# A change to a kernel

A Trainium2 kernel in raw Bass. Each change is traced through the code before it is run; then its result is given, and at the end why.

## The inputs

From the reference program:

~~~python
D_MODEL = 1024
BATCH = 1
SEQ = 1024
DEPTH = 1
CHUNK = 64
CONV_WIDTH = 3
CONV_DIM = D_MODEL // 2
CONV_GROUPS = 8
RET_HEADS = 4
RET_DIM = D_MODEL - CONV_DIM
RET_HEAD_DIM = RET_DIM // RET_HEADS
MIX_DIM = CONV_DIM + RET_DIM
IN_DIM = 3 * CONV_DIM + 4 * RET_DIM
D_FF = 4 * D_MODEL
ROPE_BASE = 10000.0
DECAY_OFFSET = 5.0
EPS = 1e-6
N_MOD = 6
A_HEADS = 8
A_HEAD_DIM = 64
A_WIDTH = A_HEADS * A_HEAD_DIM
IDX_HEADS = 4
IDX_DIM = 64
TOPK_MAX = 256
B_HEADS = 8
B_NOPE_DIM = 64
B_ROPE_DIM = 32
B_QK_DIM = B_NOPE_DIM + B_ROPE_DIM
B_V_DIM = 64
B_WIDTH = B_HEADS * B_V_DIM
Q_LORA = 256
KV_LORA = 128
ROPE_THETA = 10000.0
REL_BUCKETS = 32
REL_MAX_DIST = 128
N_BRANCHES = 2
D_FF_2 = 4 * D_MODEL
Q_BLOCK = 128
NEG_INF = -1e30
IN_SIZES = (A_WIDTH, A_HEAD_DIM, A_HEAD_DIM, IDX_HEADS * IDX_DIM, IDX_DIM, IDX_HEADS,
            Q_LORA, KV_LORA, B_ROPE_DIM, N_BRANCHES * D_MODEL)
D_IN = sum(IN_SIZES)
_drawn_inputs = setup_inputs
def setup_inputs(seed=0):
    out = dict(first_inputs(seed))
    for name, value in second_inputs(seed + 1).items():
        if name != "x":
            out[name + "_2"] = value
    return out
def setup_inputs(seed=0):
    import zlib
    import numpy as np
    out = dict(_drawn_inputs(seed))
    spreads = {}
    factors = {'b_ada': 2.948,
     'g_post_mix': 2.99,
     'g_pre_mlp': 3.041,
     'g_post_mlp': 3.231,
     'attn_norm_g_2': 6.442,
     'b_gate_2': 8.0,
     'q_latent_norm_g_2': 8.0,
     'kv_latent_norm_g_2': 8.0,
     'mlp_norm_g_2': 9.009,
     'final_norm_g_2': 7.423}
    for name, (base, spread) in spreads.items():
        noise = np.random.default_rng([zlib.crc32(name.encode()), seed]).standard_normal(out[name].shape)
        drawn = base * np.exp(spread * noise) if base else spread * noise
        out[name] = __import__('jax').numpy.asarray(drawn.astype(out[name].dtype))
    for name, factor in factors.items():
        out[name] = (out[name] * factor).astype(out[name].dtype)
    return out
~~~

## The kernel

This version passes the check below. Parts that the changes do not touch are left out, as marked.

~~~python
from contextlib import ExitStack
import numpy as np
import concourse.bass as bass
from concourse import mybir
F32 = mybir.dt.float32
F32R = mybir.dt.float32r
BF16 = mybir.dt.bfloat16
I32 = mybir.dt.int32
ALU = mybir.AluOpType
ACT = mybir.ActivationFunctionType
AX = mybir.AxisListType.X
P = 128
S = 1024
D = 1024
KC = D // P
NB = S // P
HALF = 512
DFF = 4 * D
EPS = 1e-6
RET_HEADS, RET_DIM, CHUNK = 4, 128, 64
CONV = 4
A_HEADS, A_DIM = 8, 64
IDX_HEADS, TOPK = 4, 256
B_HEADS, B_NOPE, B_ROPE, B_QK, B_V = 8, 64, 32, 96, 64
# ... lines 25 to 36 left out
    at, n = {}, 0
    for name, k in VEC_A + VEC_B:
        at[name] = n
        n += k
    return at
VCOL = vec_columns()
# ... lines 43 to 56 left out
    half = RET_DIM // 2
    inv = np.float32(10000.0) ** (-(np.arange(half, dtype=np.float32)) / np.float32(half))
    parts["inv1"] = np.tile(inv, 2)[:, None]
# ... lines 60 to 89 left out
    at, n = {}, 0
    for name, a in parts.items():
        at[name] = (n, a.shape[1])
        n += a.shape[1]
    return at, np.concatenate([np.asarray(a, np.float32) for a in parts.values()], axis=1).astype(np.float32)
CONST_AT, CONST = constants()
MAGIC = 1.5 * 2.0 ** 23
PI = float(np.nextafter(np.float32(np.pi), np.float32(0)))
TWO_PI = [6.28125, float(np.float32(0.0019350051879882812)), 2 * np.pi - 6.28125 - float(np.float32(0.0019350051879882812))]
GAMMA_BLOCK = [float((1.0 - 2.0 ** (-5.0 - h)) ** P) for h in range(RET_HEADS)]
def build(nc, x, positions, w_ada, w_in, w_out, w_fc1, w_fc2, positions_2, w_in_2, w_uq_2, w_ukv_2,
          w_branch_a_2, w_branch_b_2, w_out_2, w_ff1_2, w_ff2_2, rel_bias_2, vec, const, out):
    ctx = ExitStack()
    with ctx:
        def sem(name):
            return ctx.enter_context(nc.semaphore(name))
# ... lines 106 to 109 left out
        def place(name, words, dt=F32, at=None):
            n = words * 2 if dt == BF16 else words
            start = taken[0] if at is None else at
            t = nc.alloc_sbuf_tensor_at(name, [P, n], dt, offset=base + 4 * start)
            if at is None:
                taken[0] += words
            return t
        X0 = taken[0]
        X = place("X", KC * S)
        H0 = taken[0]
        H = place("H", KC * S, F32R)
        L0 = taken[0]
        L = place("L", KC * S, F32R)
        Y0 = taken[0]
        Y = place("Y", KC * S)
        RAW = [place(f"RAW{j}", 1024) for j in range(2)]
        WHI = [place(f"WHI{j}", 1024, F32R) for j in range(2)]
        WLO = [place(f"WLO{j}", 1024, F32R) for j in range(2)]
        IDN = place("IDN", P)
        SC = place("SC", 16)
        IDB = place("IDB", P // 2, BF16)
        TRB = place("TRB", P // 2, BF16)
        VEC = place("VEC", 144)
        MOD = place("MOD", 48)
        MODA = place("MODA", 40)
        SS = place("SS", 8)
# ... lines 136 to 141 stand in the diff
        assert WKW >= 13312, WKW
        def region(name, start, words, dt=F32):
            return place(name, words, dt, at=start)
        def chunk(t, k, n=1, rows=slice(0, P)):
# ... lines 146 to 154 stand in the diff
        CT = region("CT", K0 + 6152, S)
        SQ = [region("SQ0", K0 + 12304, S), region("SQ1", K0 + 7176, S)]
        ROT_C = region("ROT_C", K0 + 8200, S)
        ROT_S = region("ROT_S", K0 + 9224, S)
        DEC = region("DEC", K0 + 10248, 1028)
        ACC = region("ACC", K0 + 11280, S)
# ... lines 161 to 181 left out
        REACH = region("REACH", Y0 + 7664, 8)
# ... lines 183 to 185 left out
        RSUM = region("RSUM", Y0 + 7608, 8)
# ... lines 187 to 194 left out
        WUQ = region("WUQ", K0 + 10240, 2 * S)
        WUKV = region("WUKV", K0 + 12288, S)
# ... lines 197 to 204 left out
        AQH = region("AQH", K0 + 8192, 4 * S, F32R)
        QS = region("QS", H0, 8 * S, F32R)
# ... lines 207 to 220 left out
        DLT = region("DLT", K0 + 13464, 8)
# ... lines 222 to 229 left out
        XG = region("XG", Y0, 8 * S)
        OT = [region(f"OT{j}", K0 + 1024 * j, S) for j in range(4)]
        PS = ctx.enter_context(nc.psum_tensor("PS", [P, 8 * HALF], F32))
        def bank(b, n=1, rows=slice(0, P)):
            return PS[rows, b * HALF:(b + n) * HALF]
# ... lines 235 to 246 stand in the diff
        s_zero = sem("zero_ready")
        s_w = sem("weight_split")
        s_mm = sem("product_done")
        s_eva = sem("psum_read_by_act")
        s_evv = sem("psum_read_by_dve")
        s_vt = sem("vectors_transposed")
# ... lines 253 to 258 stand in the diff
        s_ss = sem("row_sums_of_squares")
        s_std = sem("root_of_mean_square")
        s_rs = sem("reciprocal_root")
        s_bc = sem("reciprocal_root_spread")
        s_yn, s_xn = sem("branch_normed"), sem("residual_added")
        a_yn, a_xn, a_sq, a_acc, a_ss, a_std, a_rs, a_bc, a_h32, a_hi, a_nlo = [sem(f"first_half_{n}") for n in [
            "branch_normed", "residual_added", "squares", "squares_added", "row_sums", "root", "reciprocal_root",
            "reciprocal_root_spread", "normed_scaled", "high_part", "low_part"]]
        s_h32 = sem("normed_scaled")
        s_hi = sem("activation_high_part")
        s_lo = sem("activation_low_part")
        s_nlo = sem("normed_low_part")
        s_dve = sem("dve_own")
# ... lines 272 to 275 left out
        s_red = sem("angles_reduced")
        s_sin = sem("sines")
# ... lines 278 to 310 left out
        eps = SC[:, 1:2]
        inv1, inv2 = SC[:, 2:3], SC[:, 3:4]
# ... lines 313 to 317 left out
        def w_tile(w, r0, kc, c0, nc_):
            return w[r0:r0 + kc * P, c0:c0 + nc_].rearrange("(k p) n -> p k n", p=P)
        def k_n(t, kc, n):
            return t[:, 0:kc * n].rearrange("p (k n) -> p k n", k=kc)
        W_IN = []
        for j in range(CONV):
            W_IN += [("xin", j, j * P), ("c", j, 1024 + j * P), ("b", j, 512 + j * P)]
# ... lines 325 to 332 stand in the diff
        for w, (kind, _, _) in enumerate(W_IN):
            OWNER[w] = "act" if kind in ("xin", "v", "g") else "dve"
        W_OUT0 = len(W_IN)
# ... lines 336 to 343 left out
        GROUPS = DFF // 512
        class Counts:
            def __init__(self, w, act, dve, f32, hi, lo, nlo):
                self.w, self.act, self.dve, self.f32, self.hi, self.lo, self.nlo = w, act, dve, f32, hi, lo, nlo
        M1 = Counts(MLP1, sum(v == "act" for v in OWNER.values()), sum(v == "dve" for v in OWNER.values()),
                    2 * KC, 3 * KC, KC, 2 * KC)
        assert M1.w % 2 == 0
# ... lines 351 to 360 stand in the diff
        Z0 = MLP1 + 8 * GROUPS
        Z_TILES = [("iw", IW), ("iq", IQ), ("iq", IQ + P), ("akik", AK), ("avkr", AV)]
# ... lines 363 to 380 left out
        def half(t, k, e):
            return t[:, k * S + e * HALF:k * S + (e + 1) * HALF]
        Z_LO = M1.lo + 4 * GROUPS
        UPS = 17
        ATT = [(b, 2 * c + e) for c in range(4) for b in range(NB) for e in range(2)]
# ... lines 386 to 390 left out
        def _(sp):
# ... lines 392 to 396 left out
            sp.dma_start(STG[:, 2 * P:3 * P], const[:, tri:tri + P]).then_inc(s_const, 16)
            sp.dma_start(ROT_S[:, :].bitcast(I32), positions.partition_broadcast(P)).then_inc(s_rot, 16)
# ... lines 399 to 426 stand in the diff
            for w in range(2, len(W_IN)):
                load_w(w, w_tile(w_in, 0, KC, W_IN[w][2], P), KC, P)
                for _ in range(ADA_PER_TILE):
                    if w >= 3 and n < ADA_STEPS:
# ... lines 431 to 437 left out
            def mlp_loads(m, up, down):
                down_v = down.rearrange("(g k p) n -> g p k n", k=4, p=P)
                def group(g):
                    for i in range(8):
                        w = 8 * g + (m.w + i)
                        sp.wait_ge(s_w, w - 1)
                        if i < 4:
                            src = up.rearrange("(k p) n -> p k n", p=P)[:, :, bass.ds(512 * g + i * P, P)]
# ... lines 446 to 525 left out
        def _(pool):
            def split(j, w, loads, n=1024, free=True):
                pool.wait_ge(s_raw[j], 16 * loads)
                if free:
                    pool.wait_ge(s_mm, w - 1)
                nc.gpsimd.tensor_add(WHI[j][:, 0:n], RAW[j][:, 0:n], ZERO[:, 0:1].to_broadcast([P, n])).then_inc(s_whi, 1)
                pool.wait_ge(s_whi, w + 1)
# ... lines 533 to 552 stand in the diff
                            pool.wait_ge(a_acc, KC * u + k)
                        other = ZERO[:, 0:1].to_broadcast([P, HALF]) if k == 0 else half(ACC, 0, e)
                        nc.gpsimd.tensor_add(half(ACC, 0, e), half(SQ[k % 2], 0, e), other
                                             ).then_inc(a_acc if e == 0 else s_acc[1], 1)
            def halves_low(v, first):
                for e in range(2):
                    for k in range(KC):
                        pool.wait_ge(*((a_hi, KC * v + k + 1) if e == 0 else (s_hi, first + k + 1)))
# ... lines 561 to 571 stand in the diff
                        split(i % 2, 8 * g + (m.w + i), 4 * g + loads(m.w + i))
                        if first and i == 1 and before is not None:
                            before()
                group(0, True)
                with pool.Fori(1, GROUPS) as g:
# ... lines 577 to 590 stand in the diff
                        a = SCORE_AT[b] + P * b
# ... lines 592 to 594 left out
            for w in range(BR0, MLP2):
                split(w % 2, w, loads(w))
                if w == BR0 + 1:
                    pool.wait_ge(s_tpd, 1)
                    for c in range(4):
                        hi = chunk(AQH, c)
                        nc.gpsimd.tensor_add(hi, chunk(AQP, c), ZERO[:, 0:1].to_broadcast([P, S])).then_inc(s_aqh, 1)
                    pool.wait_ge(s_aqh, 4)
                    for tiles, i0, i1, moved in ((48, 0, 48, s_aq), (64, 48, 64, s_aq2)):
                        pool.wait_ge(s_lg, tiles)
                        piece = lambda t, e: t[64 * e:64 * e + 64, :].rearrange("p (i n) -> p i n", n=64)[:, i0:i1]
                        to = QS[:, :].rearrange("p (i e n) -> p i e n", e=2, n=64)[:, i0:i1]
# ... lines 607 to 614 left out
        def _(pe):
            mm = nc.tensor.matmul
            def transpose(dst, src, n=P):
                return nc.tensor.transpose(dst, src, ident[0:n, 0:n])
# ... lines 619 to 632 left out
            def sums(r, acc, b):
                for t in range(NB):
                    last = mm(bank(b)[:, t:t + 1], acc[:, t * P:(t + 1) * P], ones, start=True, stop=True)
                last.then_inc(s_ss, 1)
            def spread(r, b):
                pe.wait_ge(s_rs, r + 1)
                for t in range(NB):
                    last = mm(bank(b, 2)[:, t * P:(t + 1) * P], RS[:, t:t + 1].to_broadcast([P, P]), ident,
                              start=True, stop=True)
                last.then_inc(s_bc, 1)
            pe.wait_ge(s_const, 80)
            transpose(bank(7)[:, 0:NVA], STG[0:NVA, 0:P], NVA)
# ... lines 645 to 670 stand in the diff
                    pe.wait_ge(s_r_og, h)
# ... lines 672 to 708 left out
            def first_pair(v, w, nlo):
                for e in range(2):
                    for j in range(2):
                        if e == 0:
                            pe.wait_ge(s_w, w + j + 1)
                        hi, lo = k_n(WHI[j], KC, P), k_n(WLO[j], KC, P)
                        for k in range(KC):
                            if j == 0:
                                pe.wait_ge(*((a_nlo, KC * v + k + 1) if e == 0 else (s_nlo, nlo + k + 1)))
                            for n, (wt, a) in enumerate(((hi, H), (hi, L), (lo, H))):
                                last = mm(bank(4 * j + e), wt[:, k, :], half(a, k, e),
                                          start=(k == 0 and n == 0), stop=(k == KC - 1 and n == 2))
                        if e == 1:
# ... lines 722 to 728 stand in the diff
                    ada(ADA_SUMMED_AFTER[w])
# ... lines 730 to 746 left out
            def halves_norm(u, r, squares):
                for e in range(2):
# ... lines 749 to 756 left out
                    last.then_inc(a_bc if e == 0 else s_bc, 1)
            def mlp_products(m, acts, hidden, first_of, between=None):
                (act_hi, act_lo), (hid_hi, hid_lo) = acts, hidden
                pe.wait_ge(s_eva, m.act)
                pe.wait_ge(s_evv, m.dve)
# ... lines 762 to 768 stand in the diff
                        if i < 2:
                            if not first:
                                pe.wait_ge(s_evv, 4 * g + (m.dve + i - 1))
                        elif i < 6:
# ... lines 773 to 776 left out
                        if i < 4:
                            hi, lo = k_n(WHI[i % 2], KC, P), k_n(WLO[i % 2], KC, P)
# ... lines 779 to 807 left out
            def index_scores():
# ... lines 809 to 813 left out
                for b in range(2, NB):
                    w = P * (b + 1)
                    for h in range(IDX_HEADS):
# ... lines 817 to 822 left out
                        for c in range(0, w, HALF):
                            n = min(HALF, w - c)
                            last = mm(bank(2 + 4 * (m % 2), 2)[:, c:c + n], IQB[rows, q0:q0 + P], IKB[rows, c:c + n],
                                      start=True, stop=True)
                        last.then_inc(s_ixp, 1)
# ... lines 828 to 834 stand in the diff
                    index_scores()
                if i == LATENT_SUMS:
                    for n in range(2):
# ... lines 838 to 841 left out
                        last.then_inc(s_ss, 1)
# ... lines 843 to 993 left out
            for t in range(NB):
                if t == 3:
                    pe.wait_ge(*added(7 * KC - 1))
                    sums(12, ACC, 4)
                    pe.wait_ge(s_std, 13)
                final_t(t)
        @block.scalar
        def _(act):
            A = nc.scalar.activation
            def copy_out(w, dst, fn=ACT.Copy, **kw):
# ... lines 1004 to 1027 stand in the diff
                        act.wait_ge(*((a_h32, KC * v + k + 1) if e == 0 else (s_h32, first + k + 1)))
# ... lines 1029 to 1035 stand in the diff
                        act.wait_ge(*reads(w - 2))
                    copy_out(w, CX[:, :])
                elif kind == "v":
                    copy_out(w, R_VT[:, :])
                elif kind == "g":
# ... lines 1041 to 1044 left out
                    A(R_VTOK[:, :], bank(2, 2), ACT.Copy).then_inc(s_r_vtok, 1)
                    act.wait_ge(s_r_kT, h + 1)
                    act.wait_ge(s_dec, 16)
                    A(R_KTOK[:, :], bank(6, 2), ACT.Copy, scale=DEC[:, 1024 + h:1025 + h]).then_inc(s_r_ktok, 1)
                    if h == RET_HEADS - 1:
                        act.wait_ge(s_mm, W_OUT0)
                        for k in range(4):
# ... lines 1052 to 1058 stand in the diff
                    act.wait_ge(s_ret_y, RET_HEADS)
                A(chunk(H, k), chunk(Y, k), ACT.Copy).then_inc(s_hi, 1)
            def square(n, src):
                act.wait_ge(*added(n - 2))
                A(sq_buffer(n)[:, :], src, ACT.Square).then_inc(s_sq, 1)
            for i in range(8):
# ... lines 1065 to 1067 left out
                act.wait_ge(s_mm, w + 1)
                square(KC + i, bank(w_bank(w), 2))
                copy_out(w, chunk(Y, i))
            def halves(u, r, n, first_x, first):
                def squares(e, k):
                    act.wait_ge(*((a_xn, KC * u + k + 1) if e == 0 else (s_xn, first_x + k + 1)))
                    if k >= 2:
# ... lines 1075 to 1081 stand in the diff
                for k in range(KC):
                    squares(0, k)
                for k in range(KC):
# ... lines 1085 to 1091 stand in the diff
                def group(g, first):
                    for i in range(4):
                        act.wait_ge(s_mm, 8 * g + (m.w + i + 1))
                        if not (first and i < 2):
                            act.wait_ge(s_h32, 4 * g + (m.f32 + i - 1))
                        A(RL[i % 2][:, :], bank(4 * (i % 2), 2), ACT.Relu).then_inc(s_eva, 1)
                        act.wait_ge(s_eva, 4 * g + (m.act + i + 1))
                        A(chunk(hid_hi, i), RL[i % 2][:, :], ACT.Square).then_inc(s_hi, 1)
# ... lines 1100 to 1205 left out
            for n in range(128 + 4):
                if n < 128:
# ... lines 1208 to 1213 left out
                    A(PB[n % 2][:, 0:w], bank(2 * (n % 2), 2)[:, 0:w], ACT.Exp, bias=NMX[:, n % 2:n % 2 + 1],
                      accum_out=RSUM[:, n % 4:n % 4 + 1]).then_inc(s_exp, 1)
# ... lines 1216 to 1222 left out
            for k in range(KC):
                A(chunk(H, k), chunk(YA, k) if k < 4 else chunk(YB, k - 4), ACT.Copy).then_inc(s_hi, 1)
            act.wait_ge(s_mm, OUT0)
            for k in range(KC):
                act.wait_ge(s_evv, reads(BR0 + 2 * (k // 2) + 1)[1])
                A(chunk(H, k), chunk(Y, k), ACT.Copy).then_inc(s_hi, 1)
            for i in range(8):
                act.wait_ge(*reads(OUT0 + i))
                square(5 * KC + i, chunk(X, i))
# ... lines 1232 to 1238 stand in the diff
                act.wait_ge(s_x2, k // 2 + 1)
                square(6 * KC + k, chunk(X, k))
            root(12, 4)
            for t in range(0, NB, 2):
                act.wait_ge(s_ft, t + 1)
                act.wait_ge(s_rs, 13)
# ... lines 1245 to 1248 left out
        def _(dve):
            V = nc.vector
            own = [0]
            def link(ins):
                own[0] += 1
                ins.then_inc(s_dve, 1)
                dve.wait_ge(s_dve, own[0])
            def recip(r):
                dve.wait_ge(s_std, r + 1)
                V.reciprocal(RS[:, :], SS[:, :]).then_inc(s_rs, 1)
            def low(src, k, first):
                dve.wait_ge(s_hi, first + k + 1)
                V.tensor_sub(chunk(L, k), src, chunk(H, k).bitcast(F32)).then_inc(s_lo, 1)
            def reduce_angle(t, tmp, inv):
                link(V.tensor_scalar(t, t, inv, None, ALU.mult))
                link(V.tensor_scalar(tmp, t, 1.0 / (2 * np.pi), MAGIC, ALU.mult, ALU.add))
                link(V.tensor_scalar(tmp, tmp, MAGIC, None, ALU.subtract))
                for c in TWO_PI:
# ... lines 1267 to 1312 stand in the diff
                link(V.tensor_tensor(MOD[:, 8 * g:8 * g + 8], bank(6)[:, 8 * g:8 * g + 8], VEC[:, n:n + 8], ALU.add))
# ... lines 1314 to 1323 stand in the diff
                    c32, chi, clo = (KC * v, KC * v, KC * v) if e == 0 else (n32, first, KC * i)
                    dve.wait_ge(*ready[e])
                    for k in range(KC):
                        if shift:
                            if k:
                                dve.wait_ge(scaled, c32 + k)
                            link(V.tensor_tensor(half(ACC, 0, e), half(X, k, e), bank(b + e), ALU.mult))
                        if k >= 2:
                            dve.wait_ge(high, chi + k - 1)
                            dve.wait_ge(low_part, clo + k - 1)
                        if shift:
                            V.tensor_scalar(half(SQ[k % 2], 0, e), half(ACC, 0, e), scale(k), shift(k), ALU.mult,
                                            ALU.add).then_inc(scaled, 1)
                        else:
                            V.scalar_tensor_tensor(half(SQ[k % 2], 0, e), half(X, k, e), scale(k), bank(b + e), ALU.mult,
# ... lines 1339 to 1346 stand in the diff
                src = bank(w_bank(w), 2)
                dve.wait_ge(s_mm, w + 1)
                V.scalar_tensor_tensor(R_T[:, :], src, scale, ROT_C[:, :], ALU.mult, ALU.mult).then_inc(s_rt, 1)
                for lo in (0, 64):
                    hi = 64 - lo
# ... lines 1352 to 1362 left out
            def ret_finish(h):
                dve.wait_ge(s_r_o, h + 1)
                dve.wait_ge(*reads(12 + 4 * h + 3))
                dve.wait_ge(s_r_sq, h + 1)
# ... lines 1367 to 1373 stand in the diff
            for w, (kind, h, _) in enumerate(W_IN):
                if kind == "c":
                    dve.wait_ge(s_mm, w + 1)
                    dve.wait_ge(*reads(w - 1))
                    V.tensor_tensor(CU[:, 2:S + 2], bank(w_bank(w), 2), CX[:, :], ALU.mult).then_inc(s_evv, 1)
# ... lines 1379 to 1412 left out
                for _ in range(ADA_PER_TILE):
                    if n_ada < ADA_STEPS:
# ... lines 1415 to 1421 stand in the diff
                    V.scalar_tensor_tensor(MODA[:, 16:24], MOD[:, 32:40], 1.0, gains("g_pre_mlp"), ALU.add, ALU.mult)
                    V.tensor_tensor(MODA[:, 24:32], MOD[:, 40:48], gains("g_post_mlp"), ALU.mult).then_inc(s_mod, 1)
# ... lines 1424 to 1433 left out
            def residual_and_norm(u, r, gain, first_x, scale, shift, n32, first, i):
                def half_recip(e):
                    dve.wait_ge(*((a_std, u + 1) if e == 0 else (s_std, r + 2)))
# ... lines 1437 to 1443 stand in the diff
                    for k in range(KC + 1):
                        if k < KC:
                            if k >= 2:
                                dve.wait_ge(total, n0 + k - 1)
                            V.tensor_tensor(half([CT, FT][k % 2], 0, e), half(Y, k, e), bank(2 + e), ALU.mult).then_inc(normed, 1)
                        if k:
                            dve.wait_ge(normed, n0 + k)
                            x = half(X, k - 1, e)
                            V.scalar_tensor_tensor(x, half([CT, FT][(k - 1) % 2], 0, e), gain(k - 1), x,
# ... lines 1453 to 1459 stand in the diff
                              lambda k: MOD[:, 24 + k:25 + k], KC, 2 * KC, 1)
            def mlp_dve(m, acc, hid_hi, hid_lo, squares, between=None, at_last=None):
                def group(g, first, last):
                    for i in range(4):
                        dve.wait_ge(s_eva, 4 * g + (m.act + i + 1))
                        if not (first and i == 0):
                            dve.wait_ge(s_lo, 4 * g + (m.lo + i))
# ... lines 1467 to 1526 left out
            def count(op):
                for b in selecting:
                    own[0] += 1
                    V.tensor_scalar(mask(b), scores(b), CAND[:, b - 2:b - 1].bitcast(F32), 0.0, op, ALU.add,
                                    accum_out=REACH[:, b - 2:b - 1]).then_inc(s_dve, 1)
                dve.wait_ge(s_dve, own[0])
            def latent_squares():
                dve.wait_ge(*reads(Z0 + Z_GATE - 1))
                link(V.tensor_mul(RT[0][:, :], chunk(CQB, 0), chunk(CQB, 0)))
                link(V.tensor_mul(RT[1][:, :], chunk(CQB, 1), chunk(CQB, 1)))
# ... lines 1537 to 1548 stand in the diff
            link(V.memset(KEY[:, :], 0))
# ... lines 1550 to 1714 left out
~~~

## The check

Each version is built for the chip and then run in the instruction-level simulator with its race detector on. The run must end, and the outputs must be finite and agree with the reference within bounds. A version can fail by a data race, a semaphore race, a deadlock, NaN or inf, wrong values, a read of memory that it has not written, or a refusal by the build. The simulator fills memory that was never written with NaN and refuses most reads of bytes that still belong to an earlier tile.

## Change 1, to the kernel above

~~~diff
--- before.py
+++ after.py
@@ -136,6 +136,7 @@
         RS = place("RS", 8)
         SILC = place("SILC", 8)
         ZERO = place("ZERO", 8)
+        SSQ = place("SSQ", 8)
         K0 = taken[0]
         WKW = arena_words - K0 - 16
         WK = place("WK", WKW)
@@ -146,9 +147,9 @@
             return t[rows, k * S:(k + n) * S]
         XT = region("XT", Y0, 8192)
         ADA = [region(f"ADA{j}", K0 + 1024 * j, S) for j in range(4)]
-        ADA_H = region("ADA_H", H0, KC * S)
-        ADA_L = region("ADA_L", L0, 4 * S)
-        MSUM = [region(f"MSUM{j}", a, S) for j, a in enumerate([L0 + 4096, L0 + 5120, Y0 + 4096, Y0 + 5120])]
+        ADA_FIRST = [region(f"ADA_FIRST{j}", H0 + S * j if j < 8 else K0 + S * (j - 8), S) for j in range(12)]
+        XN = region("XN", L0, KC * S)
+        MSUM = [region(f"MSUM{j}", a, S) for j, a in enumerate([K0 + 5120, Y0 + 4096, Y0 + 5120])]
         STG = region("STG", K0 + 4096, 3 * P)
         CX = region("CX", K0 + 4096, S)
         CU = region("CU", K0 + 5120, S + 2)
@@ -235,12 +236,14 @@
         xs = nc.dram_tensor("x_scratch", [P, KC * S], F32).ap()
         gs = nc.dram_tensor("gate_scratch", [16, P, S], F32).ap()
         s_const = sem("const_in")
-        s_x = [sem(f"x_in{j}") for j in range(2)]
+        s_x = [sem(f"x_in{j}") for j in range(4)]
         s_dec = sem("decays_in")
         s_rot = sem("rotation_tables")
         s_raw = [sem(f"raw_in{j}") for j in range(2)]
         s_ada_in = [sem(f"ada_in{j}") for j in range(4)]
-        s_ada_first = [sem(f"ada_first_in{j}") for j in range(4)]
+        s_ada_first = [sem(f"ada_first_in{j}") for j in range(12)]
+        s_scale = sem("scale_chunk_multiplied")
+        s_gm = sem("first_modulations_ready")
         s_msum = sem("modulation_weights_added")
         s_ada = sem("modulation_group_summed")
         s_whi = sem("weight_high_part")
@@ -253,6 +256,8 @@
         s_vec = sem("vectors_ready")
         s_silc = sem("silu_of_c")
         s_xt = sem("x_transposed")
+        s_xsq = sem("x_squared")
+        s_xs0, s_xnt, s_xnc = sem("x_normed"), sem("normed_x_transposed"), sem("normed_x_copied")
         s_xc = sem("x_copied")
         s_sq = sem("squares")
         s_acc = [sem("squares_added_by_dve"), sem("squares_added_by_pool")]
@@ -325,8 +330,8 @@
         for h in range(RET_HEADS):
             W_IN += [(n, h, 1536 + 512 * i + h * P) for i, n in enumerate(["q", "k", "v", "g"])]
         ADA_GROUPS = (1, 0, 2, 3, 4, 5)
-        ADA_STEPS = KC * len(ADA_GROUPS)
-        ADA_EARLY = 2 * KC
+        ADA_STEPS = KC * (len(ADA_GROUPS) - 1)
+        ADA_EARLY = KC
         ADA_PER_TILE = 3
         ADA_SUMMED_AFTER = {4: 2, 7: 3, 9: 4, 12: 5}
         OWNER = {}
@@ -351,10 +356,10 @@
         def sq_buffer(n):
             return (RL if n // KC in SQUARES_IN_MLP else SQ)[n % 2]
         SQUARES_IN_MLP = (3, 5, 6)
-        SQUARES_BY_POOL = (0, 2, 4)
+        SQUARES_BY_POOL = (2, 4)
         def added(n):
             by_pool = n // KC in SQUARES_BY_POOL
-            return s_acc[by_pool], sum((v // KC in SQUARES_BY_POOL) == by_pool for v in range(n + 1))
+            return s_acc[by_pool], sum((v // KC in SQUARES_BY_POOL) == by_pool for v in range(KC, n + 1))
         for g in range(GROUPS):
             for i in range(8):
                 OWNER[MLP1 + 8 * g + i] = "act" if i < 4 else "dve"
@@ -399,28 +404,33 @@
             sp.dma_start(TAB[0:BUCKETS, :], rel_bias_2).then_inc(s_tab, 16)
             c = CONST_AT["rep"][0]
             sp.dma_start(REP[:, :], const[:, c:c + P]).then_inc(s_tab, 16)
-            for j in range(2):
-                sp.dma_start(XT[:, :].rearrange("p (b d) -> p b d", b=NB)[:, :, j * HALF:(j + 1) * HALF],
-                             x.rearrange("(b p) d -> p b d", p=P)[:, :, j * HALF:(j + 1) * HALF]).then_inc(s_x[j], 16)
+            for j in range(4):
+                sp.dma_start(XT[:, :].rearrange("p (b d) -> p b d", b=NB)[:, 2 * j:2 * j + 2, :],
+                             x.rearrange("(b p) d -> p b d", p=P)[:, 2 * j:2 * j + 2, :]).then_inc(s_x[j], 16)
             def load_ada(n):
                 sp.wait_ge(s_msum, n - 3)
-                k, c = n % KC, D * ADA_GROUPS[n // KC]
+                k, c = n % KC, D * ADA_GROUPS[n // KC + 1]
                 sp.dma_start(ADA[n % 4][:, :], w_ada[k * P:(k + 1) * P, c:c + D]).then_inc(s_ada_in[n % 4], 16)
             def load_w(w, src, kc, n):
                 if w >= 2:
                     sp.wait_ge(s_w, w - 1)
                 sp.dma_start(k_n(RAW[w % 2], kc, n), src).then_inc(s_raw[w % 2], 16)
-            for j in range(4):
-                to = [ADA_H[:, 0:4 * S], ADA_H[:, 4 * S:8 * S], ADA_L[:, :], WK[:, 0:4 * S]][j]
-                sp.dma_start(to.rearrange("p (k n) -> p k n", k=4),
-                             w_tile(w_ada, HALF * (j % 2), 4, D * ADA_GROUPS[j // 2], D)).then_inc(s_ada_first[j], 16)
-                if j == 1:
-                    load_w(0, w_tile(w_in, 0, KC, W_IN[0][2], P), KC, P)
-            load_w(1, w_tile(w_in, 0, KC, W_IN[1][2], P), KC, P)
+            for w in range(2):
+                load_w(w, w_tile(w_in, 0, KC, W_IN[w][2], P), KC, P)
+            for m in range(2 * KC):
+                k = m // 2
+                if m >= 12 and m % 2 == 0:
+                    sp.wait_ge(s_msum, k - 5)
+                elif m >= 12:
+                    sp.wait_ge(s_scale, k - 5)
+                c = D * ADA_GROUPS[1 - m % 2]
+                sp.dma_start(ADA_FIRST[m % 12][:, :], w_ada[k * P:(k + 1) * P, c:c + D]).then_inc(s_ada_first[m % 12], 16)
             sp.dma_start(DEC[:, :], const[:, CONST_AT["decay"][0]:CONST_AT["decay"][0] + 1028]).then_inc(s_dec, 16)
             sp.wait_ge(s_xc, KC)
             sp.dma_start(xs, X[:, :]).then_inc(s_xs, 16)
             n = ADA_EARLY
+            sp.wait_ge(s_scale, KC)
+            sp.wait_ge(s_msum, KC)
             for _ in range(4):
                 load_ada(n)
                 n += 1
@@ -533,20 +543,11 @@
                 nc.gpsimd.tensor_sub(WLO[j][:, 0:n], RAW[j][:, 0:n], WHI[j][:, 0:n].bitcast(F32)).then_inc(s_w, 1)
             nc.gpsimd.memset(ZERO[:, :], 0.0).then_inc(s_zero, 1)
             pool.wait_ge(s_zero, 1)
-            def add_squares(first):
-                for k in range(KC):
-                    n = first + k
-                    pool.wait_ge(s_sq, n + 1)
-                    if n:
-                        pool.wait_ge(*added(n - 1))
-                    buf = sq_buffer(n)[:, :]
-                    other = ZERO[:, 0:1].to_broadcast([P, S]) if k == 0 else ACC[:, :]
-                    nc.gpsimd.tensor_add(ACC[:, :], buf, other).then_inc(s_acc[1], 1)
             def halves_added(u, first):
                 for e in range(2):
                     for k in range(KC):
                         n = first + k
-                        pool.wait_ge(*((a_sq, KC * u + k + 1) if e == 0 else (s_sq, n + 1)))
+                        pool.wait_ge(*((a_sq, KC * u + k + 1) if e == 0 else (s_sq, n + 1 - KC)))
                         if e == 1 or k == 0:
                             pool.wait_ge(*added(n - 1))
                         if e == 0 and KC * u + k:
@@ -561,11 +562,7 @@
                         nc.gpsimd.tensor_sub(half(L, k, e), half(SQ[k % 2], 0, e), half(H, k, e).bitcast(F32)
                                              ).then_inc(a_nlo if e == 0 else s_nlo, 1)
             for w in range(W_OUT0 + 8):
-                if w == 0:
-                    add_squares(0)
                 split(w % 2, w, w // 2 + 1, free=w >= 2)
-                if w == 1:
-                    halves_low(0, 0)
             def mlp_splits(m, before):
                 def group(g, first):
                     for i in range(8):
@@ -577,14 +574,14 @@
                     group(g, False)
             def before_mlp():
                 halves_added(0, 2 * KC)
-                halves_low(1, M1.hi - KC)
+                halves_low(0, M1.hi - KC)
             mlp_splits(M1, before_mlp)
             for i in range(len(Z_TILES)):
                 w = Z0 + i
                 split(w % 2, w, loads(w))
                 if i == 1:
                     halves_added(1, 4 * KC)
-                    halves_low(2, M1.hi + 4 * GROUPS)
+                    halves_low(1, M1.hi + 4 * GROUPS)
                 if i == 5:
                     for b in range(2, NB):
                         pool.wait_ge(s_idx, IDX_HEADS * (b - 1))
@@ -645,26 +642,52 @@
             transpose(bank(7)[:, NVA:NVA + NVB], STG[0:NVB, P:2 * P], NVB).then_inc(s_vt, 1)
             pe.wait_ge(s_tab, 32)
             mm(bank(6)[:, 0:8], REP[0:BUCKETS, :], TAB[0:BUCKETS, :], start=True, stop=True).then_inc(s_tp, 1)
+            def block_transposed(b):
+                for k in range(KC):
+                    last = transpose(bank(2 * (b % 2), 2)[:, k * P:(k + 1) * P], XT[:, b * D + k * P:b * D + (k + 1) * P])
+                return last
+            for b in range(NB):
+                if b % 2 == 0:
+                    pe.wait_ge(s_x[b // 2], 16)
+                if b >= 2:
+                    pe.wait_ge(s_xc, b - 1)
+                block_transposed(b).then_inc(s_xt, 1)
+            pe.wait_ge(s_silc, 1)
             for k in range(KC):
-                if k % 4 == 0:
-                    pe.wait_ge(s_x[k // 4], 16)
-                if k >= 2:
-                    pe.wait_ge(s_sq, k - 1)
-                for t in range(NB):
-                    last = transpose(bank(2 * (k % 2), 2)[:, t * P:(t + 1) * P], XT[:, t * D + k * P:t * D + (k + 1) * P])
-                last.then_inc(s_xt, 1)
-            pe.wait_ge(*added(KC - 1))
-            pe.wait_ge(s_vec, 1)
-            sums(0, ACC, 7)
+                m = 2 * k + 1
+                pe.wait_ge(s_ada_first[m % 12], 16 * (m // 12 + 1))
+                for i in range(8):
+                    at = 64 + 8 * k + i
+                    last = mm(bank(6)[:, at:at + 1], ADA_FIRST[m % 12][:, i * P:(i + 1) * P], SILC[:, k:k + 1],
+                              start=True, stop=True)
+                last.then_inc(s_scale, 1)
+                pe.wait_ge(s_xs0, k + 1)
+                if k < 2:
+                    pe.wait_ge(s_xc, NB - 1 + k)
+                else:
+                    pe.wait_ge(s_xnc, k - 1)
+                block_transposed(k).then_inc(s_xnt, 1)
             def ada(g):
-                pe.wait_ge(s_msum, KC * (g + 1))
+                pe.wait_ge(s_msum, KC * g)
                 for i in range(8):
-                    last = mm(bank(6)[:, 8 * g + i:8 * g + i + 1], MSUM[g if g < 2 else 2 + g % 2][:, i * P:(i + 1) * P],
+                    last = mm(bank(6)[:, 8 * g + i:8 * g + i + 1], MSUM[0 if g < 2 else 1 + g % 2][:, i * P:(i + 1) * P],
                               ones, start=True, stop=True)
                 last.then_inc(s_ada, 1)
-            spread(0, 2)
-            ada(0)
             ada(1)
+            def opening_pair():
+                for j in range(2):
+                    pe.wait_ge(s_w, j + 1)
+                pe.wait_ge(s_xnc, NB)
+                for k in range(KC):
+                    pe.wait_ge(s_nlo, k + 1)
+                    for j in range(2):
+                        hi, lo = k_n(WHI[j], KC, P), k_n(WLO[j], KC, P)
+                        for n, (wt, a) in enumerate(((hi, H), (hi, L), (lo, H))):
+                            for e in range(2):
+                                last = mm(bank(4 * j + e), wt[:, k, :], half(a, k, e),
+                                          start=(k == 0 and n == 0), stop=(k == KC - 1 and n == 2))
+                        if k == KC - 1:
+                            last.then_inc(s_mm, 1)
             def ret_a(h):
                 pe.wait_ge(*reads(12 + 4 * h + 2))
                 if h:
@@ -722,7 +745,7 @@
                             last.then_inc(s_mm, 1)
             for w, (kind, h, _) in enumerate(W_IN):
                 if w == 0:
-                    first_pair(0, 0, 0)
+                    opening_pair()
                 elif w >= 2:
                     product(w)
                 if w in ADA_SUMMED_AFTER:
@@ -762,7 +785,7 @@
                 def group(g, first):
                     pair = first and first_of is None
                     if pair:
-                        first_pair(1, m.w, m.nlo - KC)
+                        first_pair(0, m.w, m.nlo - KC)
                     for i in range(2 if pair else 0, 8):
                         w = 8 * g + (m.w + i)
                         pe.wait_ge(s_w, w + 1)
@@ -828,7 +851,7 @@
                         m += 1
             for i in range(len(Z_TILES)):
                 if i == 0:
-                    first_pair(2, Z0, 2 * KC)
+                    first_pair(1, Z0, 2 * KC)
                 elif i >= 2:
                     product(Z0 + i)
                 if i == 3:
@@ -1004,24 +1027,38 @@
                 act.wait_ge(s_mm, w + 1)
                 return A(dst, bank(w_bank(w), 2), fn, **kw).then_inc(s_eva, 1)
             def root(r, b, n=D):
-                act.wait_ge(s_ss, r + 1)
-                if r:
-                    act.wait_ge(s_rs, r)
+                act.wait_ge(s_ss, r)
+                act.wait_ge(s_rs, r)
                 A(SS[:, :], bank(b)[:, 0:NB], ACT.Sqrt, bias=eps, scale=1.0 / n).then_inc(s_std, 1)
             act.wait_ge(s_vt, 1)
             A(VEC[:, 0:NVA + NVB], bank(7)[:, 0:NVA + NVB], ACT.Copy).then_inc(s_vec, 1)
             act.wait_ge(s_vec, 1)
             A(SILC[:, :], VEC[:, 0:8], ACT.Silu).then_inc(s_silc, 1)
+            def block_copied(to, b):
+                return A(to[:, :].rearrange("p (k s) -> p k s", k=KC)[:, :, b * P:(b + 1) * P],
+                         bank(2 * (b % 2), 2).rearrange("p (k s) -> p k s", k=KC), ACT.Copy)
+            for b in range(NB + 1):
+                if b < NB:
+                    if b % 2 == 0:
+                        act.wait_ge(s_x[b // 2], 16)
+                    if b >= 2:
+                        act.wait_ge(s_xsq, b - 1)
+                    A(SQ[b % 2][:, :], XT[:, b * D:(b + 1) * D], ACT.Square, accum_out=SSQ[:, b:b + 1]).then_inc(s_xsq, 1)
+                if b:
+                    act.wait_ge(s_xt, b)
+                    block_copied(X, b - 1).then_inc(s_xc, 1)
+            act.wait_ge(s_xsq, NB)
+            A(SS[:, :], SSQ[:, :], ACT.Sqrt, bias=eps, scale=1.0 / D).then_inc(s_std, 1)
+            for b in range(NB):
+                act.wait_ge(s_xnt, b + 1)
+                block_copied(XN, b).then_inc(s_xnc, 1)
+            act.wait_ge(s_gm, 2)
+            act.wait_ge(s_xnc, NB)
             for k in range(KC):
-                act.wait_ge(s_xt, k + 1)
-                A(chunk(X, k), bank(2 * (k % 2), 2), ACT.Copy).then_inc(s_xc, 1)
-                if k >= 2:
-                    act.wait_ge(*added(k - 2))
-                A(SQ[k % 2][:, :], bank(2 * (k % 2), 2), ACT.Square).then_inc(s_sq, 1)
+                A(chunk(H, k), chunk(XN, k), ACT.Identity, scale=MODA[:, k:k + 1], bias=MOD[:, 8 + k:9 + k]).then_inc(s_hi, 1)
             act.wait_ge(s_red, 1)
             A(ROT_S[:, :], CT[:, :], ACT.Sin, scale=sgn1).then_inc(s_sin, 1)
             A(ROT_C[:, :], CT[:, :], ACT.Sin, scale=0.5).then_inc(s_sin, 1)
-            root(0, 7)
             def high_halves(v, first, between=None):
                 for e in range(2):
                     for k in range(KC):
@@ -1029,7 +1066,6 @@
                         A(half(H, k, e), half(SQ[k % 2], 0, e), ACT.Copy).then_inc(a_hi if e == 0 else s_hi, 1)
                         if e == 0 and k == 3 and between is not None:
                             between()
-            high_halves(0, 0)
             for w, (kind, h, _) in enumerate(W_IN):
                 if kind == "xin":
                     if h:
@@ -1052,7 +1088,7 @@
                             A(chunk(H, k), chunk(Y, k), ACT.Copy).then_inc(s_hi, 1)
                     act.wait_ge(s_r_o, h + 1)
                     A(R_SQ[:, :], bank(2, 2), ACT.Square).then_inc(s_r_sq, 1)
-                    act.wait_ge(s_ss, 1 + h + 1)
+                    act.wait_ge(s_ss, 1 + h)
                     A(SS[:, :], bank(6)[:, 0:NB], ACT.Sqrt, bias=eps, scale=1.0 / RET_DIM).then_inc(s_std, 1)
             for k in range(4, KC):
                 if k == KC - 1:
@@ -1075,7 +1111,7 @@
                         act.wait_ge(*((a_acc, KC * u + k - 1) if e == 0 else added(n + k - 2)))
                     A(half(SQ[k % 2], 0, e), half(X, k, e), ACT.Square).then_inc(a_sq if e == 0 else s_sq, 1)
                 def half_root(e):
-                    act.wait_ge(*((a_ss, u + 1) if e == 0 else (s_ss, r + 1)))
+                    act.wait_ge(*((a_ss, u + 1) if e == 0 else (s_ss, r)))
                     act.wait_ge(*((s_rs, r) if e == 0 else (a_rs, u + 1)))
                     at = slice(4 * e, 4 * e + 4)
                     A(SS[:, at], bank(e)[:, at], ACT.Sqrt, bias=eps, scale=1.0 / D).then_inc(a_std if e == 0 else s_std, 1)
@@ -1085,7 +1121,7 @@
                     squares(1, k)
                     if k == 3:
                         half_root(0)
-                high_halves(u + 1, first, lambda: half_root(1))
+                high_halves(u, first, lambda: half_root(1))
             root(5, 6)
             halves(0, 6, 2 * KC, 0, KC)
             def mlp_act(m, hid_hi, between=None):
@@ -1232,7 +1268,7 @@
                 A(chunk(A2H, i), chunk(X, i), ACT.Copy, scale=vcol("mlp_norm_g_2", i)).then_inc(s_hi, 1)
             act.wait_ge(*added(6 * KC - 1))
             def squared_roots():
-                act.wait_ge(s_bc, 12)
+                act.wait_ge(s_bc, 11)
                 A(RS2[:, :], bank(2, 2), ACT.Square).then_inc(s_rs2, 1)
             mlp_act(M2, F2H, {1: lambda: root(11, 6), 3: squared_roots})
             for k in range(KC):
@@ -1267,46 +1303,41 @@
                     link(V.scalar_tensor_tensor(t, tmp, -c, t, ALU.mult, ALU.add))
             dve.wait_ge(s_tp, 1)
             link(V.tensor_copy(DLT[:, :], bank(6)[:, 0:8]))
-            dve.wait_ge(s_rot, 16)
-            link(V.tensor_copy(CT[:, :], ROT_S[:, :].bitcast(I32)))
             dve.wait_ge(s_const, 80)
             link(V.tensor_copy(IDB[:, :], ident))
             link(V.tensor_copy(TRB[:, :], STG[:, 2 * P:3 * P]))
-            reduce_angle(CT[:, :], ROT_C[:, :], inv1)
-            V.tensor_scalar(CT[:, :], CT[:, :], PI, -PI, ALU.min, ALU.max).then_inc(s_red, 1)
             def add_square(n):
-                dve.wait_ge(s_sq, n + 1)
+                dve.wait_ge(s_sq, n + 1 - KC)
                 dve.wait_ge(*added(n - 1))
                 if n % KC == 0:
                     V.tensor_copy(ACC[:, :], sq_buffer(n)[:, :]).then_inc(s_acc[0], 1)
                 else:
                     V.tensor_add(ACC[:, :], ACC[:, :], sq_buffer(n)[:, :]).then_inc(s_acc[0], 1)
             def weigh(n):
-                g, k = n // KC, n % KC
+                g, k = n // KC + 1, n % KC
                 if n < ADA_EARLY:
-                    dve.wait_ge(s_ada_first[n // 4], 16)
-                    src = [ADA_H, ADA_H, ADA_L, WK][n // 4][:, (n % 8 if g == 0 else n % 4) * S:][:, 0:S]
+                    dve.wait_ge(s_ada_first[2 * k % 12], 16 * (2 * k // 12 + 1))
+                    src = ADA_FIRST[2 * k % 12][:, :]
                 else:
                     dve.wait_ge(s_ada_in[n % 4], 16 * ((n - ADA_EARLY) // 4 + 1))
                     src = ADA[n % 4][:, :]
                 if n:
                     dve.wait_ge(s_msum, n)
-                to = MSUM[g if g < 2 else 2 + g % 2][:, :]
+                to = MSUM[0 if g < 2 else 1 + g % 2][:, :]
                 if k == 0:
                     if g >= 4:
-                        dve.wait_ge(s_ada, g - 1)
+                        dve.wait_ge(s_ada, g - 2)
                     V.tensor_scalar(to, src, SILC[:, k:k + 1], None, ALU.mult).then_inc(s_msum, 1)
                 else:
                     V.scalar_tensor_tensor(to, src, SILC[:, k:k + 1], to, ALU.mult, ALU.add).then_inc(s_msum, 1)
+            recip(0)
+            dve.wait_ge(s_rs, 1)
             dve.wait_ge(s_silc, 1)
             for n in range(ADA_EARLY):
+                dve.wait_ge(s_xt, n + 1)
+                at = slice(n * D, (n + 1) * D)
+                V.tensor_scalar(XT[:, at], XT[:, at], RS[:, n:n + 1], None, ALU.mult).then_inc(s_xs0, 1)
                 weigh(n)
-                if n == 11:
-                    recip(0)
-            dve.wait_ge(s_sin, 2)
-            link(V.scalar_tensor_tensor(CT[:, :], ROT_C[:, :], -2.0, ROT_C[:, :], ALU.mult, ALU.mult))
-            link(V.tensor_scalar(ROT_C[:, :], CT[:, :], 1.0, None, ALU.add))
-            link(V.memset(CU[:, 0:2], 0.0))
             def modulation(g):
                 a = 8 * ADA_GROUPS[g]
                 n = VCOL["b_ada"] + a
@@ -1314,10 +1345,14 @@
             def gains(name):
                 return VEC[:, VCOL[name]:VCOL[name] + 8]
             dve.wait_ge(s_vec, 1)
-            dve.wait_ge(s_ada, 2)
-            modulation(0)
-            modulation(1)
-            link(V.scalar_tensor_tensor(MODA[:, 0:8], MOD[:, 0:8], 1.0, gains("g_pre_mix"), ALU.add, ALU.mult))
+            dve.wait_ge(s_scale, KC)
+            link(V.reduce_sum(MOD[:, 0:8], bank(6)[:, 64:128].rearrange("p (k i) -> p i k", k=KC), AX))
+            at = VCOL["b_ada"] + 8 * ADA_GROUPS[0]
+            link(V.tensor_tensor(MOD[:, 0:8], MOD[:, 0:8], VEC[:, at:at + 8], ALU.add))
+            V.scalar_tensor_tensor(MODA[:, 0:8], MOD[:, 0:8], 1.0, gains("g_pre_mix"), ALU.add, ALU.mult).then_inc(s_gm, 1)
+            dve.wait_ge(s_ada, 1)
+            at = VCOL["b_ada"] + 8 * ADA_GROUPS[1]
+            V.tensor_tensor(MOD[:, 8:16], bank(6)[:, 8:16], VEC[:, at:at + 8], ALU.add).then_inc(s_gm, 1)
             def norm_halves(v, ready, b, scale, shift, n32, first, i, between=None):
                 for e in range(2):
                     scaled, high, low_part = ((a_h32, a_hi, a_nlo), (s_h32, s_hi, s_nlo))[e]
@@ -1339,8 +1374,26 @@
                                                    ALU.mult).then_inc(scaled, 1)
                         if e == 0 and k == 5 and between is not None:
                             between()
-            dve.wait_ge(s_xc, KC)
-            norm_halves(0, ((s_bc, 1), (s_bc, 1)), 2, lambda k: MODA[:, k:k + 1], lambda k: MOD[:, 8 + k:9 + k], 0, 0, 0)
+            dve.wait_ge(s_gm, 2)
+            dve.wait_ge(s_xnc, NB)
+            for k in range(KC + 1):
+                if k < KC:
+                    if k >= 2:
+                        dve.wait_ge(s_nlo, k - 1)
+                    V.tensor_scalar(SQ[k % 2][:, :], chunk(XN, k), MODA[:, k:k + 1], MOD[:, 8 + k:9 + k], ALU.mult,
+                                    ALU.add).then_inc(s_h32, 1)
+                if k:
+                    dve.wait_ge(s_h32, k)
+                    dve.wait_ge(s_hi, k)
+                    V.tensor_sub(chunk(L, k - 1), SQ[(k - 1) % 2][:, :], chunk(H, k - 1).bitcast(F32)).then_inc(s_nlo, 1)
+            dve.wait_ge(s_rot, 16)
+            link(V.tensor_copy(CT[:, :], ROT_S[:, :].bitcast(I32)))
+            reduce_angle(CT[:, :], ROT_C[:, :], inv1)
+            V.tensor_scalar(CT[:, :], CT[:, :], PI, -PI, ALU.min, ALU.max).then_inc(s_red, 1)
+            dve.wait_ge(s_sin, 2)
+            link(V.scalar_tensor_tensor(CT[:, :], ROT_C[:, :], -2.0, ROT_C[:, :], ALU.mult, ALU.mult))
+            link(V.tensor_scalar(ROT_C[:, :], CT[:, :], 1.0, None, ALU.add))
+            link(V.memset(CU[:, 0:2], 0.0))
             def tap(j, i):
                 return vcol("conv_w", 4 * i + j)
             def rotate(w, dst, scale, done):
@@ -1367,7 +1420,7 @@
                 V.tensor_tensor(R_OG[:, :], bank(2, 2), R_G[:, :], ALU.mult).then_inc(s_r_og, 1)
                 recip(1 + h)
             def ret_out(h):
-                dve.wait_ge(s_bc, h + 2)
+                dve.wait_ge(s_bc, h + 1)
                 dve.wait_ge(s_r_og, h + 1)
                 V.tensor_tensor(chunk(Y, CONV + h), R_OG[:, :], bank(6, 2), ALU.mult).then_inc(s_ret_y, 1)
             n_ada = ADA_EARLY
@@ -1415,7 +1468,7 @@
                         weigh(n_ada)
                         n_ada += 1
                 if kind == "k" and h == 0:
-                    dve.wait_ge(s_ada, 6)
+                    dve.wait_ge(s_ada, 5)
                     for g in range(2, 6):
                         modulation(g)
                     V.tensor_tensor(MODA[:, 8:16], MOD[:, 16:24], gains("g_post_mix"), ALU.mult)
@@ -1437,7 +1490,7 @@
                     at = slice(4 * e, 4 * e + 4)
                     V.reciprocal(RS[:, at], SS[:, at]).then_inc(a_rs if e == 0 else s_rs, 1)
                 recip(r)
-                dve.wait_ge(s_bc, r + 1)
+                dve.wait_ge(s_bc, r)
                 for e in range(2):
                     normed, total = ((a_yn, a_xn), (s_yn, s_xn))[e]
                     n0 = KC * u if e == 0 else first_x
@@ -1453,7 +1506,7 @@
                                                    ALU.mult, ALU.add).then_inc(total, 1)
                         if e == 1 and k == 5:
                             half_recip(0)
-                norm_halves(u + 1, ((a_bc, u + 1), (s_bc, r + 2)), 6, scale, shift, n32, first, i, lambda: half_recip(1))
+                norm_halves(u, ((a_bc, u + 1), (s_bc, r + 1)), 6, scale, shift, n32, first, i, lambda: half_recip(1))
             dve.wait_ge(s_xr, 16)
             dve.wait_ge(s_mod, 1)
             residual_and_norm(0, 5, lambda k: MODA[:, 8 + k:9 + k], 0, lambda k: MODA[:, 16 + k:17 + k],
@@ -1537,12 +1590,12 @@
                 V.tensor_add(RT[0][:, :], RT[0][:, :], RT[1][:, :]).then_inc(s_lacc, 1)
                 V.tensor_mul(IWT[:, :], CKVB[:, :], CKVB[:, :]).then_inc(s_lacc, 1)
             def query_latents():
-                dve.wait_ge(s_bc, 10)
+                dve.wait_ge(s_bc, 9)
                 for k in range(2):
                     V.scalar_tensor_tensor(chunk(CQB, k), chunk(CQB, k), vcol("q_latent_norm_g_2", k), bank(2, 2), ALU.mult,
                                            ALU.mult).then_inc(s_lat, 1)
             def key_latents():
-                dve.wait_ge(s_bc, 11)
+                dve.wait_ge(s_bc, 10)
                 V.scalar_tensor_tensor(CKVB[:, :], CKVB[:, :], vcol("kv_latent_norm_g_2", 0), bank(6, 2), ALU.mult,
                                        ALU.mult).then_inc(s_lat, 1)
             dve.wait_ge(s_diag, NB - 2)
~~~

### Trace

1. Hunks in diff order.
 - SSQ: 8 more words, before K0.
 - ADA_FIRST: 12 slots, eight on H0, four on K0..K0+4096. XN on L0. MSUM now K0+5120, Y0+4096, Y0+5120.
 - Semaphores: s_x 4, s_ada_first 12; new s_scale, s_gm, s_xsq, s_xs0, s_xnt, s_xnc.
 - ADA_STEPS 40, ADA_EARLY 8; `added` counts from KC.
 - SP: four x loads by block, w_in tiles 0 and 1, sixteen w_ada tiles, two waits.
 - Pool: add_squares and halves_low(0, 0) removed; indices moved down.
 - PE: block transposes in banks 0-3 twice, scale columns bank 6 64:128, ada(1) bank 6 8:16, opening_pair in banks 0, 1, 4, 5.
 - ACT: row squares into SSQ, X and XN copies, H by Identity.
 - DVE: in-place scaling of XT, weigh, reduce_sum from bank 6, s_gm, h32/low loop; rotation tables moved later.
 - s_ss and s_bc waits lowered by one.

2. Space. X, H, L, Y take 32768 words, RAW/WHI/WLO 6144, the small tiles with SSQ 544, so K0 = 39456 if `taken` starts at 0. The arena size is left out. Growth is 32 bytes, against 16 words kept back by `- K0 - 16`. No visible overrun.

3. Is x transposed to the right layout? Block b puts feature chunk k in columns k*P of bank(2*(b%2), 2). `block_copied` sends (k, s) to `[:, :, b*P:(b+1)*P]`, so X[p, k*S + b*P + s]. That matches `chunk(X, k)`. For b = 2 PE waits s_xc 1, for b = 7 s_xc 6: the previous user of the bank pair has been copied.

4. Is XT overwritten while read? DVE does recip(0) after s_std, which ACT raises after `wait_ge(s_xsq, NB)`, so all squares have read XT. Block n also waits s_xt n+1, so PE has read it. PE re-reads it after `s_xs0, k + 1`. Closed. Second transposes: k=0 waits s_xc 7 (block 6 out of banks 0-1), k=1 s_xc 8, k=2 s_xnc 1, k=7 s_xnc 6. Correct.

5. ADA_FIRST recycling. m=12 goes to slot 0, read by weigh(0): SP waits s_msum 1. m=13, slot 1: s_scale 1. m=14: s_msum 2; m=15: s_scale 2. Readers of m=12 wait 16*(12//12+1) = 32. Correct. ADA (K0..K0+4096) reuses slots 8-11 only after s_scale 8 and s_msum 8. load_ada(8) is waited by weigh(8) at 16*(0+1). No cycle: neither PE nor DVE needs later SP work in this phase.

6. Deadlock in the opening? The chain is x loads, squares, s_std, recip, s_xs0, s_xnt, s_xnc, s_gm, s_hi, s_nlo, opening_pair. DVE's s_red comes after its low loop and ACT's Sin after all eight s_hi, so neither blocks the other. `added(7)` is an empty sum, a wait for 0, which is met at once.

7. L overwrites XN: chunk k-1 of L is written after `s_h32, k` (DVE read it) and `s_hi, k` (ACT read it). SQ[k%2] at k=2 waits s_nlo 1, the subtraction of k=0. H0 is written after s_gm 2, which follows s_scale 8 and s_ada 1. MSUM[0] overlaps CU, whose memset follows s_ada 1. MSUM[1] lies in XT, written after s_xnc 8. All ordered.

8. Counts. s_ss and s_bc lose one increment, s_std and s_rs keep theirs; ret_out h+1, residual r and r+1, latents 9 and 10, squared_roots 11 all fit. a_h32, a_hi, a_nlo lose their first 8, and high_halves, halves_low and first_pair drop u by one. s_h32, s_hi, s_nlo still get 8. s_sq loses 8, and readers use n+1-KC. ada(2) waits s_msum 16; weigh of g=4 waits s_ada 2. Some left-out lines may hold other waits; they are not judged.

9. Values. Odd m loads ADA_GROUPS[0] (scale), even m group ADA_GROUPS[1] (shift). Columns 64+8k+i, viewed `p i k` and summed over k, give the scale; b_ada at +8 and +0. H + L equals SQ up to rounding. Sound.

10. Bank 6, first question: is DVE's reading of the first product ordered with the scale writes? PE writes bank 6 0:8, `then_inc(s_tp, 1)`; DVE does `tensor_copy(DLT, bank(6)[:, 0:8])`. PE's next write to bank 6 is column 64 at k=0, after s_x, s_xc, s_silc and s_ada_first[1]. All come from DMA or ACT, and ACT's path to them holds no DVE wait. So nothing orders that write after the DLT copy. Before the change, spread(0, 2) waited s_rs, which DVE raised after the copy, ahead of ada(0). In time the copy is normally long past, so this pair alone is unlikely to overlap.

11. Second question: reduce_sum against ada(1). DVE ends weigh(7), raising s_msum to 8, and after s_scale 8 reads `bank(6)[:, 64:128]`. PE, after its last transposes, does `pe.wait_ge(s_msum, KC * g)` with g=1, value 8, and writes bank 6 columns 8:16. Both are released by the same weigh(7) increment: s_scale 8 was raised before PE's wait for s_xs0 8. DVE's wait on s_ada 1 comes only after the reduce, and PE has no wait for the reduce. Previously `dve.wait_ge(s_ada, 2)` stood before any read.

12. Does disjointness of columns save it? The Trainium skill's page on PSUM says a TensorE write and a VectorE access to one bank and 32-partition quadrant at once collide even at different columns, with wrong data for the reader. Both accesses cover all 128 partitions of bank 6. Therefore the pair is a bank conflict that nothing orders.

13. Weighing. Data flow, counts and layouts hold. The remaining fault is bank 6: DLT copy against scale column, and far more closely timed, reduce_sum against ada(1). The forecast is a race report on a PSUM bank; the doubt is whether the detector judges by bank or by bytes, as the bytes are disjoint.

Verdict before the run: it fails with a data race (chance of passing: 31 in 100).

### Result

The version failed with a data race.

~~~text
PsumBankConflict: PSUM bank conflict (core 0): PE WRITE(PS) and the earlier DVE READ(PS) both use PSUM bank 6, partitions 0-31, and nothing orders them: the earlier instruction is DVE instruction #1 and engine PE is only synchronized with DVE instructions through #0.
Prior Instruction I-13739 : DVE TensorCopy wait:S[bias_steps_product]>=1 out=[dt.float32@DLT_176_set:[[8, 128], [1, 8]]] in=[dt.float32@PS_set+3072:[[4096, 128], [1, 8]]]  update:S[dve_own]++1
Current Instruction I-1620 :  PE Matmult wait:S[ada_first_in1]>=16 out=[dt.float32@PS_set+3136:[[4096, 128], [1, 1]]] in=[dt.float32@SILC_68_set:[[8, 128], [1, 1]], dt.float32@ADA_FIRST1_78_set:[[1024, 128], [1, 128]]] start_tensor_calc=True stop_tensor_calc=True tile_size=(128, 128) tile_position=(0, 0) 
~~~

## Trying a fix

Step 10 found it: DVE #1, I-13739, reads bank 6 at PS+3072 for DLT; PE's I-1620 writes column 64, PS+3136, knowing DVE only through #0. PE must await that copy's `s_dve` increment. Step 11's unordered `reduce_sum` and `ada(1)` need an order too.

~~~diff
--- before.py
+++ after.py
@@ -654,4 +654,5 @@
                 block_transposed(b).then_inc(s_xt, 1)
             pe.wait_ge(s_silc, 1)
+            pe.wait_ge(s_dve, 1)
             for k in range(KC):
                 m = 2 * k + 1
@@ -1347,9 +1348,9 @@
             dve.wait_ge(s_vec, 1)
             dve.wait_ge(s_scale, KC)
+            dve.wait_ge(s_ada, 1)
             link(V.reduce_sum(MOD[:, 0:8], bank(6)[:, 64:128].rearrange("p (k i) -> p i k", k=KC), AX))
             at = VCOL["b_ada"] + 8 * ADA_GROUPS[0]
             link(V.tensor_tensor(MOD[:, 0:8], MOD[:, 0:8], VEC[:, at:at + 8], ALU.add))
             V.scalar_tensor_tensor(MODA[:, 0:8], MOD[:, 0:8], 1.0, gains("g_pre_mix"), ALU.add, ALU.mult).then_inc(s_gm, 1)
-            dve.wait_ge(s_ada, 1)
             at = VCOL["b_ada"] + 8 * ADA_GROUPS[1]
             V.tensor_tensor(MOD[:, 8:16], bank(6)[:, 8:16], VEC[:, at:at + 8], ALU.add).then_inc(s_gm, 1)
~~~

The DLT copy is the first `link`, so `s_dve` 1 covers it and later increments follow DVE's own wait. With `s_ada` 1 ahead of `reduce_sum`, both bank 6 reads follow `ada(1)`, which needs only `s_msum` 8, already raised, so no cycle arises. `ada(2)` waits for `s_msum` 16, past those reads. The remaining risk is a fault this one hid, mainly in left-out lines whose counts or regions the change affects. Chance of passing: 77 in 100.

The patched version passed the check.

The patched version passed (it was not run on a chip), which confirms the `s_dve` wait. The reordering for `reduce_sum` rests on the code, since no run reported that pair or tested that hunk alone. Both orders cure real conflicts.

"needs only `s_msum` 8, already raised" is false: PE must first pass `s_xs0` 8 and `s_xnc` 6, and DVE has issued `weigh(7)` without waiting for its increment. No cycle follows.

## Why change 1 failed

The rule, from the message and the Trainium skill's PSUM page: two engines in one bank and 32-partition quadrant must be ordered, even at disjoint columns. Before the change, `spread(0, 2)` waited for `s_rs`, raised after the copy, before `ada(0)` wrote bank 6.

On a chip an overlap raises `PSUM_COLLISION` and corrupts the read. The reported copy likely finishes long before PE arrives; the `reduce_sum` pair is much closer in time (not run).

The trace in hindsight. The forecast was right, and step 10 decided it: it names exactly the two accesses of the message. Step 12's bank rule turns them into a conflict, and the result settles step 13's doubt: the checker judges by bank and quadrant, not by bytes. Step 11's second pair is genuine by the code but was not reported; the patched version removes it by waiting for `s_ada` 1 first.

Step 11 is false in "stood before any read": the `DLT` copy read bank 6 earlier, and that wait preceded the modulation reads, not the copy. It is also false in "Both are released by the same weigh(7) increment": only PE waits for `s_msum` 8, while DVE reaches `reduce_sum` by its own program order and `s_scale` 8. The pair is unordered all the same. Step 13 weighted the `reduce_sum` pair above the one actually met first.

Step 2's arena limit and part of step 8's counts rested on left-out lines. Step 10's timing estimate was a guess.

To carry over. When a change replaces an engine's wait before a PSUM write, check each earlier read or write by another engine in the same bank and 32-partition quadrant for a semaphore path to the new first write, even if the columns are disjoint.
